# A change to a kernel

A Trainium2 kernel in raw Bass. Each change is traced through the code before it is run; then its result is given, and at the end why.

## The inputs

From the reference program:

~~~python
D_MODEL = 1024
BATCH = 1
SEQ = 1024
DEPTH = 2
CHUNK = 64
Q_BLOCK = 128
HEAD_DIM = 64
EPS = 1e-5
NEG = -1e30
A_HEADS = 4
A_V_DIM = 2 * HEAD_DIM
B_HEADS = 4
B_KV_HEADS = 2
B_GROUP = B_HEADS // B_KV_HEADS
B_WINDOW = 128
B_WIN_CHUNKS = B_WINDOW // CHUNK
C_HEADS = 4
N_ALIBI = A_HEADS + B_HEADS
D_MIX = A_HEADS * A_V_DIM + B_HEADS * HEAD_DIM + C_HEADS * HEAD_DIM
D_FF = 4 * D_MODEL
SPLIT_SIZES = (
    A_HEADS * 2 * HEAD_DIM,
    A_HEADS * 2 * HEAD_DIM,
    A_HEADS * A_V_DIM,
    B_HEADS * HEAD_DIM,
    B_KV_HEADS * HEAD_DIM,
    B_KV_HEADS * HEAD_DIM,
    C_HEADS * HEAD_DIM,
    C_HEADS * HEAD_DIM,
    C_HEADS * HEAD_DIM,
    C_HEADS,
)
D_IN = sum(SPLIT_SIZES)
kernel_name = "hybrid_diff_swa_sink_fox_block"
_drawn_inputs = setup_inputs
def setup_inputs(seed: int = 0) -> dict:
    key = jax.random.key(seed)
    ks = jax.random.split(key, 13)
    nrm = jax.random.normal
    f32 = jnp.float32
    x = nrm(ks[0], (BATCH, SEQ, D_MODEL), f32)
    w_in = nrm(ks[1], (DEPTH, D_MODEL, D_IN), f32) * D_MODEL ** -0.5
    a_lambda = 0.1 * nrm(ks[2], (DEPTH, 4, HEAD_DIM), f32)
    a_subln = 1.0 + 0.02 * nrm(ks[3], (DEPTH, A_V_DIM), f32)
    b_sinks = 0.5 * nrm(ks[4], (DEPTH, B_HEADS), f32)
    c_fbias = 3.0 + 0.5 * nrm(ks[5], (DEPTH, C_HEADS), f32)
    w_out = nrm(ks[6], (DEPTH, D_MIX, D_MODEL), f32) * D_MIX ** -0.5
    g_mix = 1.0 + 0.02 * nrm(ks[7], (DEPTH, D_MODEL), f32)
    g_mlp = 1.0 + 0.02 * nrm(ks[8], (DEPTH, D_MODEL), f32)
    w_up = nrm(ks[9], (DEPTH, D_MODEL, D_FF), f32) * D_MODEL ** -0.5
    w_down = nrm(ks[10], (DEPTH, D_FF, D_MODEL), f32) * D_FF ** -0.5
    g_final = 1.0 + 0.02 * nrm(ks[11], (D_MODEL,), f32)
    return {"x": x, "w_in": w_in, "a_lambda": a_lambda, "a_subln": a_subln, "b_sinks": b_sinks,
            "c_fbias": c_fbias, "w_out": w_out, "g_mix": g_mix, "g_mlp": g_mlp,
            "w_up": w_up, "w_down": w_down, "g_final": g_final}
def setup_inputs(seed=0):
    import zlib
    import numpy as np
    out = dict(_drawn_inputs(seed))
    spreads = {}
    factors = {'a_subln': 4.618, 'b_sinks': 37.517, 'g_final': 23.147, 'c_fbias': 22.976, 'g_mlp': 4.792}
    for name, (base, spread) in spreads.items():
        noise = np.random.default_rng([zlib.crc32(name.encode()), seed]).standard_normal(out[name].shape)
        drawn = base * np.exp(spread * noise) if base else spread * noise
        out[name] = __import__('jax').numpy.asarray(drawn.astype(out[name].dtype))
    for name, factor in factors.items():
        out[name] = (out[name] * factor).astype(out[name].dtype)
    return out
~~~

## The kernel

This version passes the check below. Parts that the changes do not touch are left out, as marked.

~~~python
import math
from contextlib import ExitStack
import numpy as np
import concourse.bass as bass
from concourse import mybir
F32 = mybir.dt.float32
F32R = mybir.dt.float32r
ALU = mybir.AluOpType
ACT = mybir.ActivationFunctionType
AX = mybir.AxisListType
P = 128
BANK = 512
# ... lines 13 to 31 left out
def hybrid_encoder(nc, x, w_in, a_lambda, a_subln, b_sinks, c_fbias, w_out, g_mix, g_mlp,
                   w_up, w_down, g_final, out):
    _, S, D = x.shape
# ... lines 35 to 75 left out
    NP = (F // P - NPLAIN) // 2
# ... lines 77 to 150 left out
    for t in range(NT):
# ... lines 152 to 154 left out
        for k, (n, s) in enumerate(now):
            if s.turns_v is not None:
                continue
# ... lines 158 to 212 left out
    PROD = 7
    P1, P5, P6, P2, P7, P3, P4 = range(PROD)
    T1, T2, T3, T4 = range(4)
    C11, C22, C12, C21 = range(4)
    assert NPLAIN == 2 and NP == 15
    KEPT = [P5, P7, P1, P2, P3, P6, P4]
    KORD = [0, 2, 4, 6, 1, 3, 5, 7]
    PHASES = [((P1, 0), (P7, 0)), ((P5, 0), (P6, 0)), ((P3, 0), (P2, 0)),
              ((P1, 1), (P7, 1)), ((P5, 1), (P6, 1)), ((P3, 1), (P2, 1)), ((P4, 0), (P4, 1))]
# ... lines 222 to 232 left out
    for g in range(STEPS):
        SUMS_AT.append(sums)
        u = 2 * g
        wanted = {(P1, P7): [("A11", ("split", u)), ("A21", ("split", u + 1))],
                  (P5, P6): [("A22", ("sum", sums)), ("A21", ("split", u)), ("A11", ("kept", u + 1))],
                  (P3, P2): [("S2", ("split", u)), ("A12", ("split", u + 1))],
                  (P4, P4): [("A22", ("split", u)), ("A22b", ("split", u + 1))]}[kinds(g)]
        mine = {}
        for name, spent in wanted:
            if kinds(g) == (P4, P4):
# ... lines 243 to 249 left out
        sums += {(P1, P7): 1, (P5, P6): 2, (P3, P2): 1, (P4, P4): 0}[kinds(g)]
# ... lines 251 to 258 left out
    with ExitStack() as ctx:
# ... lines 260 to 305 left out
        a_hi, a_lo, t_hi, t_lo, t_raw, c_block, c_pair, s_sum, t2_tile = [], [], [], [], [], [], [], [], []
        for l in range(DEPTH):
# ... lines 308 to 317 left out
            c_block.append([c_rows[:, b, H:S] for b in range(4)])
            c_pair.append(c_rows[:, 0:2, H:S])
            s_sum.append([place(f"s_sum{l}_{b}", [P, NC // 2, P], c_at + 32 * KB + 4 * KB * b + 2 * KB) for b in range(3)])
# ... lines 321 to 428 left out
        a_summed = sem("a_summed")
        a_hi_done = sem("a_hi_done")
        a_split = sem("a_split")
# ... lines 432 to 438 left out
        c_stored = {b: sem(f"c_stored{b}") for b in (C11, C22, C21)}
        t13_made = sem("t13_made")
        t2_made = sem("t2_made")
        t4_made = sem("t4_made")
        t13_stored = sem("t13_stored")
        t2_stored = sem("t2_stored")
        t4_stored = sem("t4_stored")
        v_loaded = sem("v_loaded")
        v_made = sem("v_made")
        v_stored = sem("v_stored")
        b_loaded = [sem(f"b_loaded{j}") for j in range(8)]
        b_hi_done = sem("b_hi_done")
        b_split = sem("b_split")
        d_loaded = [sem(f"d_loaded{t}") for t in range(4)]
        d_summed = sem("d_summed")
        d_hi_done = sem("d_hi_done")
        d_split = sem("d_split")
        d_kept = [sem(f"d_kept{m}") for m in range(4)]
        unit_done = sem("unit_done")
        d_added = sem("d_added")
        far_made = sem("far_made")
        block = ctx.enter_context(nc.Block())
        def w_dram(matrix, l):
            return matrix[l].rearrange("(c p) n -> p c n", p=P)
        def w_slot(l, done):
            return (DONE * l + done) % 2
        def bank_of(l, half):
            return (NHALF * l + half.index) % 2
        def pair_bank(n, which):
            if n % 2 == 0:
                return ps[2][:, 0:BANK] if which == "Z" else ps[3][:, 0:BANK] if which == "X" else ps[3][:, BANK:2 * BANK]
            return ps[1][:, 0:BANK] if which == "Z" else ps[0][:, 0:BANK] if which == "X" else ps[0][:, BANK:2 * BANK]
# ... lines 471 to 477 stand in the diff
            if (n, i) == (0, P4):
                return
            if (n, i) == (1, P4):
                engine.wait_ge(ring_stored[1], 32 * (l + 1))
            elif n:
                engine.wait_ge(product, products(l, n - 1, i))
            elif i == P3:
                engine.wait_ge(ring_stored[0], 32 * (l + 1))
            elif i in (P1, P2):
                engine.wait_ge(slab_done, DONE * l + FFN_DONE + NPLAIN - 1)
            elif i in (P6, P7):
                engine.wait_ge(slab_done, DONE * l + FFN_DONE + NPLAIN)
        def a_source(l, i):
            first, second = slice(0, P), slice(P, 2 * P)
            return {P1: a_raw[:, 0, :, first], P2: a_raw[:, 1, :, first], P4: a_raw[:, 1, :, second],
                    P5: s_sum[l][0][:], P6: s_sum[l][1][:], P7: s_sum[l][2][:], P3: s_sum[l][0][:]}[i]
        def raw_of(g, side):
            name = {P1: "A11", P7: "A21", P5: "A21", P6: "A11", P3: "S2", P2: "A12", P4: "A22b" if side else "A22"}[kinds(g)[side]]
            return LOAD_OF[g][name]
        def loaded_count(l, t, nth):
            return 16 * (TILE_LOADS[t] * l + nth + 1)
        def region_of(l, f):
            return (l + f) % 2
        def out_index(g, side):
            return 2 * g + side if g < STEPS - 4 else 2 * (STEPS - 4) + g - (STEPS - 4)
        def at_slab(half):
            return slice(half.side * BANK, (half.side + 1) * BANK)
        @block.sync
        def _(sp):
# ... lines 507 to 517 left out
            for l in range(DEPTH):
# ... lines 519 to 538 left out
                        sp.wait_ge(cum_ready, l + 1)
                        sp.dma_start(cum_saved[l].rearrange("(h s) -> h s", h=CH), cum[P - CH:P]).then_inc(cum_stored, 16)
                wo = w_dram(w_out, l)
                def load_out(k):
                    load(l, OUT + k if k < 4 else OUT + k + 1, halves_of(wo[:, :, k * P:(k + 1) * P]))
                def restore(c):
                    sp.wait_ge(turned, NHALF * l + mix_ready[c])
                    sp.dma_start(xt[:, c], x_saved[:, c]).then_inc(x_back[c], 16)
                for k in range(3):
                    load_out(k)
                for c in range(LATE):
                    restore(c)
                load_out(3)
                c0 = chunk_of(LATE)
                load(l, EXTRA, [(w_raw[:, NPARTIAL * i:NPARTIAL * (i + 1)].rearrange("p a n -> p (a n)"),
                                 wo[:, c0 + i, 0:NPARTIAL * P]) for i in range(2)])
                load_out(4)
                restore(6)
                load_out(5)
                load_out(6)
                restore(7)
                load_out(7)
                up = w_dram(w_up, l).rearrange("p c (m n) -> m p c n", n=P)
                up_pair = w_up[l].rearrange("(h c p) n -> h p c n", p=P, h=2)
                down = w_down[l].rearrange("(g c p) (m n) -> g m p c n", p=P, c=NC, n=P)
                def load_a(n, h):
                    if n == 0:
                        sp.wait_ge(ss_done, 2 * l + 1)
                        sp.wait_ge(last_done, NPARTIAL * (l + 1))
                        if l:
                            sp.wait_ge(a_split, products(l - 1, NP - 1, P4))
                    else:
                        sp.wait_ge(a_split, products(l, n - 1, P6 if h == 0 else P4))
                        if (n, h) == (1, 0):
                            sp.wait_ge(a_summed, 4 * NP * l + 3)
                    at = (NPLAIN + 2 * n) * P
                    sp.dma_start(a_raw[:, h], up_pair[h, :, :, at:at + 2 * P]).then_inc(a_loaded[h], 16)
                def store_ring(m):
                    sp.wait_ge(u_squared, (NPLAIN + 4 * NP) * l + m + 1)
                    for dst, at in ((kept(P2 if m else P1, -1), 0), (kept(P3, -1) if m else plain_saved, H)):
                        sp.dma_start(dst, ring[m][:, at:at + H]).then_inc(ring_stored[m], 16)
                def kept(i, n):
                    return b_saved[KEPT.index(i), (n + 1) // 2, :, (n + 1) % 2]
                def store_block(n, b):
                    sp.wait_ge(u_squared, (NPLAIN + 4 * NP) * l + NPLAIN + 4 * n + b + 1)
                    sp.dma_start(kept({C11: P1, C22: P3, C21: P2}[b], n), c_block[l][b]).then_inc(c_stored[b], 16)
                both_t = b_saved[0:2].rearrange("i d p n s -> d n p i s")
                far_t = far[:].rearrange("p (i s) -> p i s", i=2)
                def store_t13(n):
                    sp.wait_ge(t13_made, NP * l + n + 1)
                    sp.dma_start(both_t[(n + 1) // 2, (n + 1) % 2], far_t).then_inc(t13_stored, 16)
                def store_t2(n):
                    sp.wait_ge(t2_made, NP * l + n + 1)
                    sp.dma_start(kept(P6, n), t2_tile[l][:]).then_inc(t2_stored, 16)
                def store_t4(n):
                    sp.wait_ge(t4_made, NP * l + n + 1)
                    sp.dma_start(kept(P4, n), t4_tile(l, n)).then_inc(t4_stored, 16)
                def load_plain(p, n):
                    sp.wait_ge(t13_stored, 16 * (NP * l + n))
                    if 4 * l + p:
                        sp.wait_ge(v_stored, 16 * (4 * l + p))
                    for m in range(NPLAIN):
                        sp.wait_ge(ring_stored[m], 32 * (l + 1))
                    first = kept((P1, P3, P3, P2)[p], -1)
                    second = (plain_saved, plain_saved, kept(P5, -1), kept(P6, -1))[p]
                    for src, at in ((first, 0), (second, H)):
                        sp.dma_start(far[:, at:at + H], src).then_inc(v_loaded, 16)
                def store_plain(p):
                    sp.wait_ge(v_made, 4 * l + p + 1)
                    sp.dma_start(kept((P5, P7, P6, P4)[p], -1), far[:, 0:H]).then_inc(v_stored, 16)
                down = w_down[l].rearrange("(n t p) d -> t p n d", p=P, t=2)
                def load_d(g, name):
                    t, nth, last = LOAD_OF[g][name]
                    f, m = g // 4, g % 4
                    if last is None:
                        if t == 0:
                            sp.wait_ge(product, products(l, NP - 1, P5))
                        elif t < 3:
                            sp.wait_ge(a_split, products(l, NP - 1, P4))
                        else:
                            sp.wait_ge(c_added, 4 * NP * (l + 1))
                    else:
                        how, at, before = last
                        if how == "sum":
                            sp.wait_ge(d_summed, NSUMS * l + at + 1)
                        else:
                            sp.wait_ge(d_split, UNITS * l + at + 1)
                        if how == "kept":
                            sp.wait_ge(d_kept[before % 4], 16 * (2 * l + (before // 4 >= 3) + 1))
                    group = PHASES[f][1 if name == "A22b" else 0][1]
                    if name == "S2":
                        sp.wait_ge(d_kept[m], 16 * (2 * l + group + 1))
                        src = s_saved[l, group, m]
                    else:
                        half, col = int(name[2]) - 1, (2 * m + int(name[1]) - 1) * P
                        src = down[half, :, NC * group:NC * (group + 1), col:col + P]
                    sp.dma_start(d_raw[t][:], src).then_inc(d_loaded[t], 16)
# ... lines 636 to 640 left out
                def load_b(f, j):
# ... lines 642 to 645 left out
                    if f == 0:
                        sp.wait_ge(product, products(l, NP - 1, (P5, P6, P7, P4)[j // 2]))
                    elif f == 1:
                        sp.wait_ge(product, products(l, NP - 1, P4))
                        if j == 0:
                            sp.wait_ge(c_stored[C11], 16 * NP * (l + 1))
                            sp.wait_ge(t13_made, NP * (l + 1))
                            sp.wait_ge(t4_stored, 16 * (NP * (l + 1) - 1))
                        elif j == 1:
                            sp.wait_ge(c_stored[C22], 16 * NP * (l + 1))
                            sp.wait_ge(t2_made, NP * (l + 1))
                        elif j == 2:
                            sp.wait_ge(t4_stored, 16 * NP * (l + 1))
                        elif j == 3:
                            sp.wait_ge(t2_stored, 16 * NP * (l + 1))
                            sp.wait_ge(c_stored[C21], 16 * NP * (l + 1))
                    else:
                        sp.wait_ge(unit_done, UNITS * l + 8 * (f - 2) + 6 + side + 1)
                    stored = {P1: c_stored[C11], P3: c_stored[C22], P2: c_stored[C21], P5: t13_stored, P7: t13_stored,
                              P6: t2_stored, P4: t4_stored}[i]
                    sp.wait_ge(stored, 16 * (NP * l + 2 * d + 1))
                    if d == 0:
                        if i in (P1, P2, P3):
                            sp.wait_ge(ring_stored[0 if i == P1 else 1], 32 * (l + 1))
                        else:
                            sp.wait_ge(v_stored, 64 * (l + 1))
                    at = 2 * j
                    sp.dma_start(b_raw[region_of(l, f)][:, at:at + 2], b_saved[KEPT.index(i), d]).then_inc(b_loaded[j], 16)
                for m in range(min(3, NPLAIN)):
                    load(l, FFN_LOAD + m, halves_of(up[m]))
                load_a(0, 0)
# ... lines 677 to 696 stand in the diff
                        store_plain(n - 2)
                    store_block(n, C11)
                    store_block(n, C22)
                load_d(0, "A21")
                store_t13(NP - 2)
                store_block(NP - 2, C21)
                store_t2(NP - 2)
                store_t4(NP - 2)
                load_b(0, 0)
                load_d(0, "A11")
# ... lines 707 to 721 stand in the diff
                load_b(1, 0)
                load_b(1, 1)
                for g in range(STEPS):
                    f, m = g // 4, g % 4
                    if f + 1 < NPH and m < 3:
                        load_b(f + 1, 2 * m + 2)
                        load_b(f + 1, 2 * m + 3)
                    if g + 1 < STEPS and kinds(g + 1) == (P5, P6):
                        keep_s2(g + 1)
                    if g + 2 < STEPS:
                        for name in LOAD_OF[g + 2]:
                            load_d(g + 2, name)
                    if f + 2 < NPH and m == 3:
                        load_b(f + 2, 0)
                        load_b(f + 2, 1)
            for i in range(4):
                w = D // 4
                sp.wait_ge(rows_done, sum(1 for c in range(2 * i + 2) if c not in BY_ACT))
                if any(c in BY_ACT for c in range(2 * i + 2)):
                    sp.wait_ge(rows_scaled, sum(1 for c in range(2 * i + 2) if c in BY_ACT))
                sp.dma_start(out_rows[:, :, i * w:(i + 1) * w], rows[:, :, i * w:(i + 1) * w]).then_inc(out_done, 16)
            sp.wait_ge(out_done, 4 * 16)
        @block.gpsimd
        def _(pool):
            pool.memset(par_raw[:], 0.0).then_inc(setup_pool, 1)
            pool.memset(ident_raw[:], 0.0).then_inc(setup_pool, 1)
            pool.memset(causal_raw[:], 0.0).then_inc(setup_pool, 1)
            pool.iota(far[:], [[-1, S]], base=S - P, channel_multiplier=1,
                      allow_small_or_imprecise_dtypes=True).then_inc(setup_pool, 1)
            pool.iota(near[:], [[-1, 2 * P]], base=P, channel_multiplier=1,
# ... lines 752 to 811 left out
        def _(act):
# ... lines 813 to 866 left out
            act.drain()
            A.activation(rms_col[:], row_sq[:], ACT.Sqrt, bias=eps[:, 0:1], scale=1.0 / D).then_inc(rms_done, 1)
            for l in range(DEPTH):
# ... lines 870 to 895 left out
                act.drain()
                A.activation(g_tmp, g_tmp, ACT.Exp, scale=-1.0)
                act.drain()
# ... lines 899 to 969 left out
                    if s.step in SCALE_AT and s.first:
                        rms_of_heads(*SCALE_AT[s.step])
                if slots[-1].summed is not None:
                    finish_o(slots[-1].summed)
                finish_o(NT - 1)
                rms_of_heads(3, 4)
                for half in MIX_LAST:
                    half_high(half)
                h_hi = wide_hi[there]
                for f, c in enumerate(OFIN):
                    act.wait_ge(evacuated, EVACS * l + IN + NPARTIAL + f + 1)
                    prepare(2 * l, f, c, h_hi, 2 * NC * l + NC + c)
                    if c in (4, 5):
                        split_load(l, OUT + c + 3)
                    if c >= 6:
                        split_load(l, FFN_LOAD + c - 6)
                def scale_t(c):
                    A.activation(t_raw[l][:, T3, c], xt[:, c, H:S], ACT.Copy,
                                 scale=param[:, 2 * NC * l + NC + c:2 * NC * l + NC + c + 1]).then_inc(t_scaled, 1)
                def t_high(i):
                    act.wait_ge(t_made, 8 * l + 4 + (T1, T3, T2, T4).index(i) + 1)
                    A.activation(t_hi[l][:, i], t_raw[l][:, i], ACT.Copy).then_inc(t_hi_done, 1)
                def square_ring(m):
                    act.wait_ge(evacuated, EVACS * l + FFN_EVAC + m + 1)
                    A.activation(ring[m % 2][:], ring[m % 2][:], ACT.Square).then_inc(u_squared, 1)
                def square_block(n, b):
                    act.wait_ge(c_added, 4 * (NP * l + n) + b + 1)
                    A.activation(c_block[l][b], c_block[l][b], ACT.Square).then_inc(u_squared, 1)
                def copy_out(n, i):
# ... lines 999 to 1005 stand in the diff
                    A.activation(c_block[l][b], pair_bank(n, bank), ACT.Copy, scale=sign).then_inc(c_copied, 1)
                def a_high(n, i):
                    free_slot(act, l, n, i)
                    if i in (P1, P2, P4):
                        act.wait_ge(a_loaded[0 if i == P1 else 1], 16 * (NP * l + n + 1))
                    else:
                        act.wait_ge(a_summed, 4 * (NP * l + n) + (P5, P6, P7, P3).index(i) + 1)
                    A.activation(a_slot(l, n, i)[0][:], a_source(l, i), ACT.Copy).then_inc(a_hi_done, 1)
                def d_high(u):
                    g, side = u // 2, u % 2
                    i = kinds(g)[side]
                    t, nth, _ = raw_of(g, side)
                    if u < 3:
                        act.wait_ge(product, products(l, NP - 1, (P6, P4, P7)[u]))
                    else:
                        act.wait_ge(unit_done, UNITS * l + u - 2)
                    if i in (P5, P6, P7, P3):
                        act.wait_ge(d_summed, NSUMS * l + SUMS_AT[g] + (2 if i == P6 else 1))
                    else:
                        act.wait_ge(d_loaded[t], loaded_count(l, t, nth))
                    A.activation(d_hi[u % 3][:], d_raw[t][:], ACT.Copy).then_inc(d_hi_done, 1)
                def b_high(f, j):
                    r = region_of(l, f)
                    act.wait_ge(b_loaded[j], 16 * (NPH * l + f + 1))
                    A.activation(b_hi[r][:, 2 * j:2 * j + 2], b_raw[r][:, 2 * j:2 * j + 2], ACT.Copy).then_inc(b_hi_done, 1)
                def finish(k):
                    c = KORD[k]
                    act.wait_ge(d_added, OUTS * l + (2 * (STEPS - 8) + 2 * (c // 2) + 2 if k < NC // 2
                                                     else 2 * (STEPS - 4) + c // 2 + 1))
                    if k == 0:
                        act.wait_ge(unit_done, UNITS * l + UNITS - 8)
                        act.wait_ge(d_split, UNITS * l + UNITS - 8)
                    if l + 1 < DEPTH:
                        A.activation(wide_hi[there][:, c], xt[:, c], ACT.Copy,
                                     scale=param[:, 2 * NC * (l + 1) + c:2 * NC * (l + 1) + c + 1]).then_inc(h_hi_done, 1)
                    act.wait_ge(sq_added, NC * (2 * l + 1) + k)
                    A.activation(sq_one[:], xt[:, c], ACT.Square).then_inc(squared, 1)
                    if l + 1 < DEPTH:
                        spill(c)
                        return
                    A.activation(y_rows[c][:], xt[:, c], ACT.Copy,
                                 scale=param[:, 2 * DEPTH * NC + c:2 * DEPTH * NC + c + 1]).then_inc(y_ready, 1)
                for c in range(NC // 2):
                    scale_t(c)
                root_mean_square(2 * l)
                a_high(0, P1)
                t_high(T1)
                rms_to_rows(2 * l + 1)
                t_high(T2)
                t_high(T3)
                a_high(0, P5)
# ... lines 1057 to 1078 stand in the diff
                        copy_out(n, P1)
                    a_high(n + 1, P1)
                    copy_out(n, P5)
                    copy_out(n, P6)
                    a_high(n + 1, P5)
                    a_high(n + 1, P6)
                    square_block(n, C11)
                    a_high(n + 1, P2)
                    a_high(n + 1, P7)
                    square_block(n, C22)
                    a_high(n + 1, P3)
                    square_block(n, C12)
                    a_high(n + 1, P4)
                    square_block(n, C21)
                copy_out(NP - 1, P1)
                copy_out(NP - 1, P5)
                copy_out(NP - 1, P6)
                d_high(0)
                b_high(0, 0)
                b_high(0, 1)
                square_block(NP - 1, C11)
                b_high(0, 2)
                b_high(0, 3)
                square_block(NP - 1, C22)
                d_high(1)
                square_block(NP - 1, C12)
                b_high(0, 4)
                b_high(0, 5)
                square_block(NP - 1, C21)
                b_high(0, 6)
                b_high(0, 7)
                for g in range(STEPS):
# ... lines 1111 to 1117 left out
                    if f + 1 < NPH:
                        b_high(f + 1, 2 * m + 1)
                        continue
# ... lines 1121 to 1136 left out
        def _(dve):
# ... lines 1138 to 1149 left out
            V.drain()
# ... lines 1151 to 1159 left out
            V.drain()
# ... lines 1161 to 1195 left out
            V.drain()
            for l in range(DEPTH):
# ... lines 1198 to 1235 left out
                V.drain()
                V.tensor_tensor(g_tmp, g_tmp, g_in, ALU.subtract)
                V.drain()
# ... lines 1239 to 1244 left out
                def lambdas():
                    dve.wait_ge(setup_act, 1)
                    for n in range(DEPTH):
# ... lines 1248 to 1250 left out
                        V.drain()
                        V.tensor_scalar(neg_lam[:, n:n + 1], neg_lam[:, n:n + 1], -lam_init, None, ALU.add)
                    V.drain()
                def biased_max(t, ph):
# ... lines 1255 to 1282 left out
                    V.drain()
# ... lines 1284 to 1292 left out
                def combine(t):
# ... lines 1294 to 1298 left out
                    V.drain()
                    V.tensor_scalar(lam_ratio[:, c:c + 1], inv_sum[:, c + 1:c + 2], a_sum[:, n * NQ + i:n * NQ + i + 1],
                                    neg_lam[:, l:l + 1], ALU.mult, ALU.mult)
                    V.drain()
# ... lines 1303 to 1305 left out
                def invert_sums(t):
                    c = (2 * t) % 8
                    dve.wait_ge(exp_done, 2 * NT * l + 2 * t + 2)
                    if ORDER[t // NQ][0] == "B":
                        V.tensor_tensor(row_sum[:, c:c + 2], row_sum[:, c:c + 2], sink_exp[:, c:c + 2], ALU.add)
                        V.drain()
# ... lines 1312 to 1348 left out
                def variances(n0, n1):
# ... lines 1350 to 1353 left out
                    V.drain()
# ... lines 1355 to 1404 left out
                V.drain()
# ... lines 1406 to 1426 left out
                def make_t(k):
# ... lines 1428 to 1434 left out
                    V.drain()
# ... lines 1436 to 1443 left out
                    V.drain()
                    for c in pair:
                        t = V.scalar_tensor_tensor(out=raw[:, T4, c], in0=xt[:, c + 4, 0:H], scalar=gain[:, c + 4:c + 5],
# ... lines 1447 to 1450 left out
                    V.tensor_tensor(t_lo[l][:, i], t_raw[l][:, i], t_hi[l][:, i].bitcast(F32), ALU.subtract).then_inc(t_split, 1)
                def hidden(m):
                    dve.wait_ge(slab_done, DONE * l + FFN_DONE + m + 1)
                    V.scalar_tensor_tensor(out=ring[m][:], in0=ps[m % 2][:], scalar=0.0, in1=inv_rms[:], op0=ALU.max,
                                           op1=ALU.mult).then_inc(evacuated, 1)
                def sum_a(n, k):
                    a11, a12 = a_raw[:, 0, :, 0:P], a_raw[:, 1, :, 0:P]
                    a21, a22 = a_raw[:, 0, :, P:2 * P], a_raw[:, 1, :, P:2 * P]
                    s1, s2, s3 = [t[:] for t in s_sum[l]]
                    out, x, y, op = [(s1, a21, a22, ALU.add), (s2, s1, a11, ALU.subtract), (s3, a11, a21, ALU.subtract),
                                     (s1, s2, a12, ALU.subtract)][k]
                    if k == 0:
                        for h in range(2):
                            dve.wait_ge(a_loaded[h], 16 * (NP * l + n + 1))
                        if n == 0:
                            dve.wait_ge(h_spent, l + 1)
                    V.tensor_tensor(out, x, y, op).then_inc(a_summed, 1)
                def a_low(n, i):
                    dve.wait_ge(a_hi_done, products(l, n, i))
                    hi, lo = a_slot(l, n, i)
                    V.tensor_tensor(lo[:], a_source(l, i), hi[:].bitcast(F32), ALU.subtract).then_inc(a_split, 1)
                def add_block(n, b):
                    i, bank, copies, op = {C11: (P2, "Y", 1, ALU.add), C22: (P7, "X", 2, ALU.add), C12: (P3, "Z", 3, ALU.subtract)}[b]
                    dve.wait_ge(c_copied, 3 * (NP * l + n) + copies)
                    dve.wait_ge(product, products(l, n, i))
                    V.tensor_tensor(c_block[l][b], c_block[l][b], pair_bank(n, bank), op).then_inc(c_read, 1)
                def rectify(n, b):
                    rms = inv_rms[:, H * (b in (C12, C22)):H * (b in (C12, C22)) + H]
                    src = c_block[l][b]
                    if b == C21:
# ... lines 1481 to 1486 stand in the diff
                far_t = far[:].rearrange("p (i s) -> p i s", i=2)
                def squared_blocks(n, b):
                    return (NPLAIN + 4 * NP) * l + NPLAIN + 4 * n + b + 1
                def make_t13(n):
                    dve.wait_ge(u_squared, squared_blocks(n, C12))
                    if NP * l + n:
                        dve.wait_ge(t13_stored, 16 * (NP * l + n))
                    pieces = 4 * l + min(max(n - 1, 0), 4)
                    if pieces:
                        dve.wait_ge(v_stored, 16 * pieces)
                    if n == 0:
                        dve.wait_ge(product, products(l, 0, P4))
                    V.tensor_tensor(far_t, c_pair[l], c_block[l][C12].unsqueeze(1).to_broadcast([P, 2, H]),
                                    ALU.subtract).then_inc(t13_made, 1)
                def make_t2(n):
                    if NP * l + n:
                        dve.wait_ge(t2_stored, 16 * (NP * l + n))
                    V.drain()
# ... lines 1505 to 1510 stand in the diff
                    dve.wait_ge(v_loaded, 32 * (4 * l + p + 1))
                    V.tensor_tensor(far_t[:, 0], far_t[:, 0], far_t[:, 1], ALU.add if p == 2 else ALU.subtract).then_inc(v_made, 1)
                def d_sums(g):
                    def have(name):
                        t, nth, _ = LOAD_OF[g][name]
                        dve.wait_ge(d_loaded[t], loaded_count(l, t, nth))
                        return d_raw[t][:]
                    if kinds(g) == (P1, P7):
                        a11, a21 = have("A11"), have("A21")
                        V.tensor_tensor(a21, a11, a21, ALU.subtract).then_inc(d_summed, 1)
                    elif kinds(g) == (P5, P6):
                        a22, a21 = have("A22"), have("A21")
                        V.tensor_tensor(a21, a21, a22, ALU.add).then_inc(d_summed, 1)
                        a11 = have("A11")
                        V.drain()
                        V.tensor_tensor(a11, a21, a11, ALU.subtract).then_inc(d_summed, 1)
                    elif kinds(g) == (P3, P2):
                        s2, a12 = have("S2"), have("A12")
                        V.tensor_tensor(s2, s2, a12, ALU.subtract).then_inc(d_summed, 1)
                def d_low(u):
                    t, _, _ = raw_of(u // 2, u % 2)
                    dve.wait_ge(d_hi_done, UNITS * l + u + 1)
                    V.tensor_tensor(d_lo[u % 3][:], d_raw[t][:], d_hi[u % 3][:].bitcast(F32), ALU.subtract).then_inc(d_split, 1)
                def b_low(f, j):
                    r, at = region_of(l, f), slice(2 * j, 2 * j + 2)
                    dve.wait_ge(b_hi_done, 8 * NPH * l + 8 * f + j + 1)
                    V.tensor_tensor(b_lo[r][:, at], b_raw[r][:, at], b_hi[r][:, at].bitcast(F32), ALU.subtract).then_inc(b_split, 1)
                def d_add(g, side):
                    i, m = kinds(g)[side], g % 4
                    if i == P4 and side == 0:
# ... lines 1541 to 1547 left out
                    V.drain()
                    if i == P1:
# ... lines 1550 to 1552 left out
                    elif i == P7:
                        e = lower.rearrange("p (t s) -> p t s", t=2)
                        e = V.tensor_tensor(e, e, two, ALU.add)
                    elif i == P5:
                        e = V.tensor_tensor(second, second, two, ALU.subtract)
                    elif i == P6:
                        V.tensor_tensor(lower[:, 0:H], lower[:, 0:H], bank, ALU.add)
                        e = V.tensor_tensor(second, second, two, ALU.add)
                    elif i == P3:
                        e = V.tensor_tensor(upper[:, H:S], upper[:, H:S], bank, ALU.subtract)
                    elif i == P2:
                        e = V.tensor_tensor(upper[:, 0:H], upper[:, 0:H], bank, ALU.add)
                    else:
                        e = V.tensor_tensor(lower[:, 0:H], lower[:, 0:H], bank, ALU.add)
                    e.then_inc(d_added, 1)
                make_t(0)
                invert_rms(2 * l + 1)
                a_low(0, P1)
                make_t(1)
                V.drain()
                dve.wait_ge(rms_out, 2 * l + 2)
                t_low(T1)
                sum_a(0, 0)
                V.drain()
                sum_a(0, 1)
                a_low(0, P5)
                t_low(T2)
                a_low(0, P6)
                a_low(0, P2)
                hidden(0)
                sum_a(0, 2)
                t_low(T3)
                a_low(0, P7)
# ... lines 1586 to 1628 stand in the diff
                    V.drain()
                    if ahead:
                        sum_a(n + 1, 3)
                    rectify(n, C11)
                    if ahead:
                        a_low(n + 1, P6)
                        a_low(n + 1, P2)
                    add_block(n, C22)
                    V.drain()
                    rectify(n, C22)
                    if 2 <= n < 6:
                        make_plain_t(n - 2)
                    if ahead:
                        a_low(n + 1, P7)
                    else:
                        d_low(0)
                        for j in range(4):
                            b_low(0, j)
                        d_sums(0)
                    add_block(n, C12)
                    V.drain()
                    rectify(n, C12)
                    if ahead:
                        a_low(n + 1, P3)
                    else:
                        d_low(1)
                        b_low(0, 4)
                        b_low(0, 5)
                    rectify(n, C21)
                    if ahead:
                        a_low(n + 1, P4)
                make_t13(NP - 1)
                make_t2(NP - 1)
                make_t4(NP - 1)
# ... lines 1663 to 1668 left out
                for g in range(STEPS):
# ... lines 1670 to 1680 left out
                    if f + 1 < NPH:
                        b_low(f + 1, 2 * m + 1)
                        continue
                    for k in ((0, 1), (2, 3, 4), (5,), (6,))[m]:
                        next_low(k)
                    if m == 1 and l + 1 < DEPTH:
                        dve.wait_ge(far_made, l + 1)
                        V.scalar_tensor_tensor(out=far[:], in0=far[:], scalar=-1.0, in1=far[:], op0=ALU.mult, op1=ALU.min)
                        V.drain()
# ... lines 1690 to 1693 left out
                V.drain()
# ... lines 1695 to 1701 left out
            V.drain()
            for c in range(NC):
                if c in BY_ACT:
                    continue
# ... lines 1706 to 1709 left out
        def _(pe):
# ... lines 1711 to 1743 left out
            for l in range(DEPTH):
# ... lines 1745 to 1810 left out
                def dense(pieces):
                    for s, c in pieces:
                        if s < IN:
# ... lines 1814 to 1820 left out
                            continue
# ... lines 1822 to 1941 left out
                for f, k in enumerate(OFIN):
                    if f < 2:
                        continue
# ... lines 1945 to 1949 left out
                    if k < NPARTIAL:
# ... lines 1951 to 1954 left out
                        continue
# ... lines 1956 to 1982 left out
                def pair(n):
# ... lines 1984 to 1992 left out
                    multiply(n, P1, "X", f_hi[:, lower, first], f_lo[:, lower, first], True)
                    if n == 0:
                        pe.wait_ge(t_split, 4 * l + 1)
                    multiply(n, P5, "Z", tt_hi[:, T1], tt_lo[:, T1], True)
# ... lines 1997 to 1999 left out
                    multiply(n, P6, "X", tt_hi[:, T2], tt_lo[:, T2], False)
                    multiply(n, P2, "Y", f_hi[:, upper, first], f_lo[:, upper, first], True)
# ... lines 2002 to 2004 left out
                    multiply(n, P7, "X", tt_hi[:, T3], tt_lo[:, T3], False)
                    multiply(n, P3, "Z", f_hi[:, upper, second], f_lo[:, upper, second], False)
# ... lines 2007 to 2009 left out
                    multiply(n, P4, "X", tt_hi[:, T4], tt_lo[:, T4], False)
# ... lines 2011 to 2072 left out
~~~

## The check

Each version is built for the chip and then run in the instruction-level simulator with its race detector on. The run must end, and the outputs must be finite and agree with the reference within bounds. A version can fail by a data race, a semaphore race, a deadlock, NaN or inf, wrong values, a read of memory that it has not written, or a refusal by the build. The simulator fills memory that was never written with NaN and refuses most reads of bytes that still belong to an earlier tile.

## Change 1, to the kernel above

~~~diff
--- before.py
+++ after.py
@@ -471,7 +471,9 @@
         def products(l, n, i):
             return PROD * (NP * l + n) + i + 1
         def t4_tile(l, n):
-            return s_sum[l][0][:].rearrange("p c m -> p (c m)") if n == NP - 2 else c_block[l][C12]
+            if n == NP - 2:
+                return s_sum[l][0][:].rearrange("p c m -> p (c m)")
+            return c_block[l][C12 if n == NP - 1 else C21]
         def a_slot(l, n, i):
             return (far_hi, far_lo) if (n, i) == (0, P4) else (a_hi[l][i], a_lo[l][i])
         def free_slot(engine, l, n, i):
@@ -677,20 +679,25 @@
                 load_a(0, 1)
                 store_ring(0)
                 load_a(1, 0)
-                for n in range(NP - 1):
-                    load_a(n + 1, 1)
-                    if n == 0:
-                        store_ring(1)
-                        store_block(0, C11)
-                        store_block(0, C22)
+                load_a(1, 1)
+                store_ring(1)
+                store_block(0, C11)
+                store_block(0, C22)
+                for n in range(1, NP - 1):
+                    if n == 1:
+                        store_t13(0)
+                        store_block(0, C21)
+                        store_t2(0)
                         load_a(2, 0)
-                        continue
-                    store_t13(n - 1)
-                    store_block(n - 1, C21)
-                    store_t2(n - 1)
-                    store_t4(n - 1)
+                        load_a(2, 1)
+                    else:
+                        load_a(n + 1, 1)
+                        store_t13(n - 1)
+                        store_block(n - 1, C21)
+                        store_t2(n - 1)
                     if 2 <= n < 6:
                         load_plain(n - 2, n)
+                    store_t4(n - 1)
                     if n + 2 < NP:
                         load_a(n + 2, 0)
                     if 2 <= n < 6:
@@ -707,15 +714,15 @@
                 load_b(0, 1)
                 load_b(0, 2)
                 load_b(0, 3)
-                store_block(NP - 1, C11)
                 load_b(0, 4)
                 load_b(0, 5)
                 load_d(1, "A11")
+                store_block(NP - 1, C11)
                 store_block(NP - 1, C22)
                 load_b(0, 6)
                 load_b(0, 7)
+                load_d(1, "A21")
                 store_t13(NP - 1)
-                load_d(1, "A21")
                 store_block(NP - 1, C21)
                 store_t2(NP - 1)
                 store_t4(NP - 1)
@@ -999,7 +1006,8 @@
                     b, bank, sign = {P1: (C11, "X", 1.0), P5: (C22, "Z", -1.0), P6: (C12, "X", 1.0)}[i]
                     act.wait_ge(product, products(l, n, i))
                     if NP * l + n:
-                        act.wait_ge(t4_stored if b == C12 else c_stored[b], 16 * (NP * l + n))
+                        if b != C12:
+                            act.wait_ge(c_stored[b], 16 * (NP * l + n))
                         act.wait_ge(t2_made if b == C22 else t13_made, NP * l + n)
                     if n == 0:
                         act.wait_ge(slab_done, DONE * l + FFN_DONE + NPLAIN)
@@ -1057,22 +1065,23 @@
                 a_high(0, P6)
                 a_high(0, P2)
                 copy_out(0, P1)
+                t_high(T4)
                 square_ring(0)
                 a_high(0, P7)
                 copy_out(0, P5)
                 copy_out(0, P6)
-                t_high(T4)
                 a_high(0, P3)
                 a_high(0, P4)
+                a_high(1, P1)
                 square_ring(1)
-                a_high(1, P1)
+                a_high(1, P5)
                 square_block(0, C11)
+                a_high(1, P6)
                 square_block(0, C22)
                 square_block(0, C12)
-                a_high(1, P5)
                 square_block(0, C21)
                 copy_out(1, P1)
-                for i in (P6, P2, P7, P3, P4):
+                for i in (P2, P7, P3, P4):
                     a_high(1, i)
                 for n in range(1, NP - 1):
                     if n > 1:
@@ -1481,6 +1490,7 @@
                         dve.wait_ge(product, products(l, n, P4))
                         if NP * l + n:
                             dve.wait_ge(c_stored[C21], 16 * (NP * l + n))
+                            dve.wait_ge(t4_stored, 16 * (NP * l + n) - 16 * (n == NP - 1))
                         src = pair_bank(n, "X")
                     V.scalar_tensor_tensor(out=c_block[l][b], in0=src, scalar=0.0, in1=rms, op0=ALU.max,
                                            op1=ALU.mult).then_inc(c_added, 1)
@@ -1505,6 +1515,8 @@
                     V.tensor_tensor(t2_tile[l][:], c_block[l][C22], far[:, 0:H], ALU.add).then_inc(t2_made, 1)
                 def make_t4(n):
                     dve.wait_ge(u_squared, squared_blocks(n, C21))
+                    if n < NP - 2:
+                        dve.wait_ge(c_stored[C21], 16 * (NP * l + n + 1))
                     V.drain()
                     V.tensor_tensor(t4_tile(l, n), c_block[l][C21], t2_tile[l][:], ALU.subtract).then_inc(t4_made, 1)
                 def make_plain_t(p):
@@ -1586,43 +1598,44 @@
                 V.drain()
                 sum_a(0, 3)
                 a_low(0, P3)
+                a_low(0, P4)
                 t_low(T4)
                 add_block(0, C11)
                 add_block(0, C22)
-                a_low(0, P4)
                 hidden(1)
                 a_low(1, P1)
+                sum_a(1, 0)
                 V.drain()
+                sum_a(1, 1)
                 rectify(0, C11)
+                a_low(1, P5)
                 rectify(0, C22)
                 add_block(0, C12)
                 V.drain()
                 rectify(0, C12)
-                sum_a(1, 0)
-                V.drain()
-                sum_a(1, 1)
-                a_low(1, P5)
                 rectify(0, C21)
                 make_t13(0)
+                a_low(1, P6)
+                a_low(1, P2)
                 make_t2(0)
-                make_t4(0)
                 sum_a(1, 2)
                 V.drain()
                 sum_a(1, 3)
-                for i in (P6, P2, P7, P3, P4):
-                    a_low(1, i)
+                a_low(1, P7)
+                a_low(1, P3)
+                a_low(1, P4)
                 for n in range(1, NP):
                     ahead = n + 1 < NP
                     if n > 1:
                         make_t13(n - 1)
                         make_t2(n - 1)
-                        make_t4(n - 1)
                     if ahead:
                         a_low(n + 1, P1)
                         sum_a(n + 1, 0)
                         V.drain()
                         sum_a(n + 1, 1)
                         a_low(n + 1, P5)
+                    make_t4(n - 1)
                     add_block(n, C11)
                     if ahead:
                         sum_a(n + 1, 2)
~~~

### Trace

1. Hunks in the diff's order.
 - `t4_tile`: T4 of n < NP-2 moves from `c_block[l][C12]` to C21, in place. n = 13 stays in `s_sum[l][0]` and n = 14 in C12.
 - sync, first part: `load_a(1, 1)` and the block-0 stores are unrolled. `load_a(2, 0)` moves after `store_t2(0)`. `store_t4(n - 1)` moves after `load_plain`.
 - sync, tail: `store_block(NP - 1, C11)` moves later and `load_d(1, "A21")` earlier.
 - `copy_out`: C12 loses its wait on `t4_stored`.
 - scalar prologue: `t_high(T4)` is earlier; `a_high(1, P1)`, `(1, P5)`, `(1, P6)` are interleaved with the squares.
 - `rectify` C21: gains a wait on `t4_stored`.
 - `make_t4`: gains a wait on `c_stored[C21]` for n < NP-2.
 - vector prologue and loop: `sum_a(1, 0)`, `sum_a(1, 1)`, `a_low(1, P5)`, `a_low(1, P6)`, `a_low(1, P2)` move up; `make_t4(n - 1)` moves after `a_low(n + 1, P5)`.

2. In-place T4. Could it overwrite C21 before the block reaches DRAM? `make_t4(0)` waits `c_stored[C21]` >= 16, which is the full completion of `store_block(0, C21)`, and `squared_blocks(n, C21)` covers the square. The next writer is `rectify(1, C21)`. It waits `t4_stored` >= 16, so the T4 store has read the block. At n = 7 the count is 16 * 7, covering T4 of 0..6. At n = 14 it is 16 * 14 - 16 = 16 * 13, covering 0..12. T4 of 13 lies in `s_sum`, so that reduction is right.

3. C12 without the `t4_stored` wait. For n < 13, C12 is read by `make_t13`, and `copy_out` still waits `t13_made`. In layer 0, T4 of n = 14 is stored from C12. `load_b(1, 2)` waits `t4_stored` >= 16 * NP * (l + 1) before issuing; its `b_loaded[2]` feeds `b_high(1, 2)` on the scalar engine, which is in front of layer 1's `copy_out`. That access is ordered.

4. `t2_tile`. `make_t4(0)` now runs after `a_low(2, P5)`, but still before `make_t2(1)` on the same engine, and `make_t2` drains before it writes. Closed.

5. Could the prologue stall at l = 0? The sync queue reaches `load_a(1, 1)`, which needs `a_split` >= products(0, 0, P4) = 7. `a_low(0, P4)` now precedes `add_block(0, C11)`. It needs `a_high(0, P4)`, which follows three `copy_out` calls that wait for products, not for `add_block`. The seven increments can arrive.
 `square_ring(1)` needs `hidden(1)`, which follows `add_block(0, C22)`; that needs two copies and product P7, all available earlier. `a_high(1, P5)` needs `sum_a(1, 0)`, which needs both halves of pair 1, just loaded. `a_high(1, P6)` needs `sum_a(1, 1)`, before `rectify(0, C11)`. `copy_out(1, P1)` needs `t13_made` >= 1; `make_t13(0)` stands before `a_low(1, P2)`, whose high part follows that copy. No cycle appears among the printed lines; the matrix engine's omitted waits cannot be added.

6. Loop on the sync queue. At n = 1, `load_a(2, 0)` and `load_a(2, 1)` precede `store_t4(0)`, and `make_t4(0)` needs pair 2 loaded through `a_low(2, P5)`. At n = 2, `load_a(3, 1)` needs `a_low(2, P4)`, after `rectify(1, C21)`, which needs the already issued `store_t4(0)`. At n = 5, `load_plain(3, 5)` needs `t13_stored` 80 in layer 0, issued just before. These close.

7. `s_sum` reuse. `sum_a(1, 0)` writes s1 after `a_low(0, P3)`, its last reader. `sum_a(1, 3)` rewrites s1 after `a_low(1, P5)`. `sum_a(1, 1)` writes s2 after `a_low(0, P6)`. Reads of s1 and s2 after these writes have a drain in between. Closed.

8. `a_raw` reuse. May `load_a(2, 0)` overwrite half 0 while pair 1 is still needed? Its only own wait, in the `else` branch, is `sp.wait_ge(a_split, products(l, n - 1, P6 if h == 0 else P4))`. For l = 0, n = 2, h = 0 the threshold is 7 * 1 + 2 + 1 = 10. The extra wait on `a_summed` applies only for `(n, h) == (1, 0)`.
 The increments of `a_split` are 7 for pair 0, then `a_low(1, P1)` 8, `a_low(1, P5)` 9, `a_low(1, P6)` 10. So `a_low(1, P6)` opens the wait.

9. Which reads of half 0 come after that increment? `sum_a(1, 2)` computes `(s3, a11, a21, ALU.subtract)`, with `a11 = a_raw[:, 0, :, 0:P]` and `a21 = a_raw[:, 0, :, P:2 * P]`. Both lie in `a_raw[:, 0]`, exactly the destination of `load_a(2, 0)`.
 Before the change the vector order was `sum_a(1, 2)`, drain, `sum_a(1, 3)`, then `a_low(1, P6)`, so count 10 implied that the read was over. After it the order is `a_low(1, P6)`, `a_low(1, P2)`, `make_t2(0)`, `sum_a(1, 2)`. Count 10 no longer covers the read.

10. Does an earlier wait on the sync queue cover it? In order they are `load_a(1, 1)` (`a_split` 7), `store_ring(1)` and the block stores (`u_squared`), `store_t13(0)` (`t13_made` 1), `store_block(0, C21)` (`u_squared`), and `store_t2(0)` (`t2_made` 1). The latest vector instruction among these is `make_t2(0)`, which stands directly before `sum_a(1, 2)`. The squares waited for are those of `ring[1]` and of pair 0, whose inputs come from `hidden(1)` and from rectifies before `make_t13(0)`. None is caused by `sum_a(1, 2)`, whose increment goes to `a_summed`; nobody consults it before this load. Moving `load_a(2, 0)` behind `store_t2(0)` therefore stops one instruction short.

11. Is program order any help? The two accesses are on different queues, one a DMA. The Trainium skill's architecture overview says engines run in parallel and synchronise only through semaphores. Its DMA page puts the first byte of a hardware-generated DMA at about 0.6 µs, so the read may often start, or even finish, first and yield the right number; that is timing, not an ordering. The read is unordered with the DMA write, in both layers.

12. Do the steady-state trips share it? In the loop `sum_a(n + 1, 2)` and `sum_a(n + 1, 3)` still come before `a_low(n + 1, P6)`; at n = 7, `load_a(9, 0)` waits for `a_low(8, P6)`, after `sum_a(8, 2)`. Only pair 1 is exposed. Half 1 is safe: `load_a(2, 1)` waits `a_low(1, P4)`, after `sum_a(1, 3)` has read `a12`.

13. Tail. `store_block(NP - 1, C11)` still precedes `load_b(1, 0)`, which waits for its count. The order of the `load_d` waits rests partly on `LOAD_OF`, whose construction is left out, so nothing is claimed there.

14. Ranking. The T4 relocation is properly fenced and no stall was found ahead of the fault. The first fault met is in layer 0: the DMA of `load_a(2, 0)` writes `a_raw[:, 0]` with nothing ordering it after the vector read in `sum_a(1, 2)`. The missing order holds on every schedule, and values may well stay right. The forecast is a report by the race detector.

Verdict before the run: it fails with a data race (chance of passing: 6 in 100).

### Result

The version failed with a data race.

~~~text
RaceCondition: Single-core race (core 0)
WRITE(a_raw_95) without proper synchronization with prior op READ(a_raw_95) which is DVE instruction #1100, but this WRITE is only synchronized with DVE instructions through #1099. The current op is SDMA packets on HWDGE queue of SP (qSPDynamicHW) engines 0,1,2,3,4,5,6,7,8,9,10,11,12,13,14,15 (#93 on engine 0).
Prior Instruction I-7938 : DVE TensorTensor out=[dt.float32@s_sum0_2_133_set:[[512, 128], [1, 512]]] in=[dt.float32@a_raw_95_set:[[2048, 128], [256, 4], [1, 128]], dt.float32@a_raw_95_set+128:[[2048, 128], [256, 4], [1, 128]]] op=AluOpType.subtract  update:S[a_summed]++1
Current Instruction I-345 :  SP DMACopy wait:S[a_split]>=10 out=[dt.float32@a_raw_95_set:[[2048, 128], [256, 4], [1, 256]]] in=[dt.float32@in_w_up_dram_set+768:[[4096, 128], [524288, 4], [1, 256]]] queue=qSPDynamicHW mode=Copy oob_is_err=True cce_op=AluOpType.bypass single_packet=False ant_dge_precooked=True  update:S[a_loaded0]+=16
~~~

## Trying a fix

Steps 8 to 10: current I-345 is `load_a(2, 0)`, waiting `a_split` 10; prior I-7938, DVE #1100, is `sum_a(1, 2)`. Dropping C12's `t4_stored` wait also left `store_t4(NP - 1)` with no `t4_stored` wait that covers its predecessor. Both get waits on SP.

~~~diff
--- before.py
+++ after.py
@@ -572,6 +572,6 @@
                     else:
                         sp.wait_ge(a_split, products(l, n - 1, P6 if h == 0 else P4))
-                        if (n, h) == (1, 0):
-                            sp.wait_ge(a_summed, 4 * NP * l + 3)
+                        if h == 0 and n < 3:
+                            sp.wait_ge(a_summed, 4 * (NP * l + n - 1) + 3)
                     at = (NPLAIN + 2 * n) * P
                     sp.dma_start(a_raw[:, h], up_pair[h, :, :, at:at + 2 * P]).then_inc(a_loaded[h], 16)
@@ -595,4 +595,6 @@
                 def store_t4(n):
                     sp.wait_ge(t4_made, NP * l + n + 1)
+                    if n == NP - 1:
+                        sp.wait_ge(t4_stored, 16 * (NP * l + n))
                     sp.dma_start(kept(P4, n), t4_tile(l, n)).then_inc(t4_stored, 16)
                 def load_plain(p, n):
~~~

For n = 2 the load waits for `a_summed` 7 in layer 0 and 67 in layer 1, the increment of `sum_a(1, 2)`, which needs nothing later on the sync queue. The last T4 store waits for the fourteen already issued in its layer, so `load_b(1, 0)` cannot count it early. Neither wait closes a cycle in the printed lines. The tail's left-out load table and aliases remain the risk. Chance of passing: 82 in 100.

The patched version passed the check.

The pass confirms the patched version in the simulator; it was not run on a chip. The `a_summed` wait cures the reported race and keeps the reordering. The `t4_stored` wait was not tested alone, and no message reports the fault it is meant for. `load_b(1, 0)` waits for `16 * (NP * (l + 1) - 1)`, the fourteen earlier T4 stores of its layer, after the fifteenth is issued. In change 1 no `t4_stored` wait covers the fourteenth store before the fifteenth is issued, but `make_t4(14)` follows `b_low(0, 0)`, and `load_b(0, 0)` stands behind the fourteenth store on the same queue, so the fifteenth's increments cannot fill the count early. Lines 642 to 645 of `load_b` are left out, and what the load would overwrite rests on placements that are not printed. The added wait holds the layer's last T4 store until the one before it has landed, as the `copy_out` wait did in the passing kernel.

## Why change 1 failed

A refill of `a_raw` must be ordered after each read of the half it overwrites. `load_a` takes that order from `a_split`, a count that stands for a place in the vector queue. In the passing order `sum_a(1, 2)` and `sum_a(1, 3)` stood before `a_low(1, P6)`, so the threshold also covered the read.

A chip can be harmed: by the Trainium skill's architecture overview, engines run in parallel and only semaphores order them, so the DMA may overwrite a11 and a21 under the read. Wrong values on a chip: not run.

The trace in hindsight. Steps 8 to 10 decided it and hold.

Step 7 is false in "Reads of s1 and s2 after these writes have a drain in between". `sum_a(1, 3)` writes s1, and `a_low(1, P3)` reads it with only `a_low(1, P7)` between. That read is ordered by `a_hi_done` >= 13, reached through `a_high(1, P3)`, which waits `a_summed` >= 8.

Step 3's call of `b_high(1, 2)` lies in left-out lines. Step 5 left the matrix engine's waits open and step 13 left `LOAD_OF` open; the patched version's pass covers both in the simulator. Layer 1's copy of the race is not named by the message.

Step 14's "The T4 relocation is properly fenced" holds by the printed lines. The trace did not ask what orders the T4 stores among themselves once `copy_out` loses its wait. `rectify(14, C21)` waits only for the stores of 0..12, but `make_t4(14)` follows `b_low(0, 0)`, and `load_b(0, 0)` is issued behind `store_t4(13)` on the same queue, so the store of 13 has landed before that of 14 is issued. The patched version carries a wait there.

To carry over. When instructions on one engine are reordered around an increment that frees a buffer, list every read of that buffer and check that each is still ordered before that increment, or before another increment for which the refill waits.
